# A change to a kernel

A Trainium2 kernel in raw Bass. Each change is traced through the code before it is run; then its result is given, and at the end why.

## The inputs

From the reference program:

~~~python
D_MODEL = 1024
BATCH = 1
SEQ = 512
DEPTH = 1
ATT_HEADS = 8
ATT_KV_HEADS = 2
ATT_HEAD_DIM = 64
ROT_DIM = ATT_HEAD_DIM // 4
ROPE_THETA = 500000.0
WINDOW = 128
ATT_BLOCK = 128
HG_HEADS = 4
HG_DIM = 128
HG_CHUNK = 64
ATT_WIDTH = ATT_HEADS * ATT_HEAD_DIM
KV_WIDTH = ATT_KV_HEADS * ATT_HEAD_DIM
HG_WIDTH = HG_HEADS * HG_DIM
MIX_WIDTH = ATT_WIDTH + HG_WIDTH
IN_SIZES = (ATT_WIDTH, KV_WIDTH, KV_WIDTH, HG_WIDTH, HG_WIDTH, HG_WIDTH, HG_WIDTH, HG_WIDTH)
IN_WIDTH = ATT_WIDTH + 2 * KV_WIDTH + 5 * HG_WIDTH
D_FF = 2816
FFN_RES_WEIGHT = 0.5
EPS = 1e-6
NEG_INF = -1e30
kernel_name = "hymba_swa_hgrn2_macaron_encoder"
_drawn_inputs = setup_inputs
def setup_inputs(seed: int = 0) -> dict:
    key = jax.random.key(seed)
    ks = jax.random.split(key, 24)
    f32 = jnp.float32
    def w(k, shape, fan_in):
        return jax.random.normal(k, shape, f32) * (fan_in ** -0.5)
    def gain(k, shape):
        return 1.0 + 0.02 * jax.random.normal(k, shape, f32)
    return {
        "x": jax.random.normal(ks[0], (BATCH, SEQ, D_MODEL), f32),
        "ffn1_pre_norm": gain(ks[1], (DEPTH, D_MODEL)),
        "ffn1_post_norm": gain(ks[2], (DEPTH, D_MODEL)),
        "ffn1_w_gate": w(ks[3], (DEPTH, D_MODEL, D_FF), D_MODEL),
        "ffn1_w_up": w(ks[4], (DEPTH, D_MODEL, D_FF), D_MODEL),
        "ffn1_w_down": w(ks[5], (DEPTH, D_FF, D_MODEL), D_FF),
        "mix_pre_norm": gain(ks[6], (DEPTH, D_MODEL)),
        "mix_post_norm": gain(ks[7], (DEPTH, D_MODEL)),
        "w_in": w(ks[8], (DEPTH, D_MODEL, IN_WIDTH), D_MODEL),
        "attn_sink": 0.5 * jax.random.normal(ks[9], (DEPTH, ATT_HEADS), f32),
        "attn_out_norm": gain(ks[10], (DEPTH, ATT_WIDTH)),
        "hgrn_lb_fwd": 0.1 * jax.random.normal(ks[11], (DEPTH + 1, HG_WIDTH), f32),
        "hgrn_lb_bwd": 0.1 * jax.random.normal(ks[12], (DEPTH + 1, HG_WIDTH), f32),
        "hgrn_out_norm": gain(ks[13], (DEPTH, HG_DIM)),
        "w_out": w(ks[14], (DEPTH, MIX_WIDTH, D_MODEL), MIX_WIDTH),
        "ffn2_pre_norm": gain(ks[15], (DEPTH, D_MODEL)),
        "ffn2_post_norm": gain(ks[16], (DEPTH, D_MODEL)),
        "ffn2_w_gate": w(ks[17], (DEPTH, D_MODEL, D_FF), D_MODEL),
        "ffn2_w_up": w(ks[18], (DEPTH, D_MODEL, D_FF), D_MODEL),
        "ffn2_w_down": w(ks[19], (DEPTH, D_FF, D_MODEL), D_FF),
    }
def setup_inputs(seed=0):
    import zlib
    import numpy as np
    out = dict(_drawn_inputs(seed))
    spreads = {}
    factors = {'ffn1_pre_norm': 3.014,
     'ffn1_post_norm': 4.543,
     'mix_post_norm': 11.357,
     'attn_sink': 8.0,
     'attn_out_norm': 55.595,
     'hgrn_lb_fwd': 153.344,
     'hgrn_lb_bwd': 32.487,
     'hgrn_out_norm': 95.633,
     'ffn2_pre_norm': 19.771,
     'ffn2_post_norm': 121.066}
    for name, (base, spread) in spreads.items():
        noise = np.random.default_rng([zlib.crc32(name.encode()), seed]).standard_normal(out[name].shape)
        drawn = base * np.exp(spread * noise) if base else spread * noise
        out[name] = __import__('jax').numpy.asarray(drawn.astype(out[name].dtype))
    for name, factor in factors.items():
        out[name] = (out[name] * factor).astype(out[name].dtype)
    return out
~~~

## The kernel

This version passes the check below. Parts that the changes do not touch are left out, as marked.

~~~python
import numpy as np
import concourse.bass as bass
from concourse import mybir
from contextlib import ExitStack
P = 128
TOK = 512
D = 1024
F = 2816
KD = D // P
KF = F // P
KP = KF // 2
TT = TOK // P
HQ, HKV, DH = 8, 2, 64
G = HQ // HKV
NH = 4
ROT = 16
THETA = 500000.0
WINDOW = 128
EPS = 1e-6
SCALE = DH ** -0.5
NSLOT = 4
TAIL = 4
BIG = 8e30
SLOT = KD * P
C_Q, C_K, C_V = 0, 512, 640
# ... lines 26 to 32 stand in the diff
N_DOWN = 2 * KP
FFN1 = 0
MIX = N_UP + N_DOWN
MIX_UNITS = 26
OUT = MIX + MIX_UNITS
# ... lines 38 to 45 stand in the diff
    counts = (3,) * 10 + (2,) + (1, 1, 1, 1, 1, 2, 1, 1, 1, 1, 1) + (0, 2, 1, 2, 1, 1, 1, 1, 1, 1, 1) + (1, 2, 1, 2, 1, 2, 1, 2, 0, 0, 0)
    parts = [(n, p) for n in range(4 + 3, MIX_UNITS) for p in range(4)]
    return parts[:8], [[parts.pop(8) for _ in range(c)] for c in counts]
def squares():
    out = [("x", 0, c) for c in range(TT)]
    out += [("y", 1, 0, c) for c in range(TT)]
    for c in range(TT):
        out += [("y", 1, 1, c), ("x", 1, c)]
    out += [("a", c) for c in range(TT)]
    for c in range(TT):
        out += [("y", 2, 0, c), ("y", 2, 1, c), ("x", 2, c)]
    out += [("y", 3, h, c) for h in range(2) for c in range(TT)]
    return out
def host_tables():
    pos = np.arange(TOK, dtype=np.float32)
    half = ROT // 2
    inv = np.exp(np.float32(-np.log(THETA)) * np.arange(half, dtype=np.float32) * np.float32(2.0 / ROT)).astype(np.float32)
    ang = (pos[:, None] * inv[None, :]).astype(np.float32).astype(np.float64)
    cos = np.ones((P, TOK), np.float32)
    sin = np.zeros((P, TOK), np.float32)
    for s in range(2):
        for d in range(half):
            a, b = s * DH + d, s * DH + half + d
            cos[a] = cos[b] = np.cos(ang[:, d])
            sin[a], sin[b] = -np.sin(ang[:, d]), np.sin(ang[:, d])
    ident = np.eye(P, dtype=np.float32)
    q = np.arange(P)[:, None]
    k = np.arange(3 * P)[None, :] - P
    band = np.where(np.abs(k - q) <= WINDOW, 0.0, -BIG).astype(np.float32)
    levels = []
    s = np.arange(P)
    for lv in range(7):
# ... lines 78 to 89 left out
def encoder_layer(nc, io, out):
# ... lines 91 to 93 left out
    with ctx:
        def sb(name, shape, dt=fp32, to=ctx):
            return to.enter_context(nc.sbuf_tensor(name, shape, dt))
        def sem(name):
            return ctx.enter_context(nc.semaphore(name))
        NV = 4 * NH + 1
        vec_rows = sb("vec_rows", [NV, P])
        vecs = sb("vecs", [P, NV])
        lbr = vecs[:, 0:4 * NH].rearrange("p (d r h) -> p d r h", d=2, r=2)
# ... lines 103 to 121 left out
        ps = [ctx.enter_context(nc.psum_tensor(f"ps{b}", [P, 512], fp32)) for b in range(8)]
        BC = ps[7]
        def place(*wanted):
            with ExitStack() as region:
                return [region.enter_context(nc.sbuf_tensor(n, s, d)) for n, s, d in wanted]
# ... lines 127 to 139 left out
        _, S = place(("to_S", [P, 85 * K + K // 2], fp32), ("S", [P, SRING, 3 * P], fp32))
# ... lines 141 to 144 left out
        HG = [Qh[:, 0, :]] + [W[:, 0, h, :] for h in range(1, NH)]
# ... lines 146 to 148 left out
        hgn = vecs[:, 4 * NH:NV]
# ... lines 150 to 155 left out
        second_full = [sem(f"second_full{j}") for j in range(G)]
# ... lines 157 to 159 left out
        weights_in, att_norm_in = sem("weights_in"), sem("att_norm_in")
        vecs_turned, lb_max, lb_exp = (sem(n) for n in ("vecs_turned", "lb_max", "lb_exp"))
        y_ready, squared, z_done, y_summed, root_y = (sem(n) for n in ("y_ready", "squared", "z_done", "y_summed", "root_y"))
        x_ready, root_x, xhat_ready, x_turned, xh_ready, xl_ready = (
            sem(n) for n in ("x_ready", "root_x", "xhat_ready", "x_turned", "xh_ready", "xl_ready"))
        gate_sig, gate_taken, up_scaled, h_ready = (sem(n) for n in ("gate_sig", "gate_taken", "up_scaled", "h_ready"))
        vchain, pchain = sem("vchain"), sem("pchain")
        wide_ready, wide_sig, wide_taken = (sem(n) for n in ("wide_ready", "wide_sig", "wide_taken"))
        proj_taken, proj_sig, decay_done = sem("proj_taken"), sem("proj_sig"), sem("decay_done")
        query_tanh = sem("query_tanh")
        keys_grown, keys_mixed = sem("keys_grown"), sem("keys_mixed")
        base_ready, gated, tree_ready = sem("base_ready"), sem("gated"), sem("tree_ready")
        scores_ready, scores_masked, scores_copied = sem("scores_ready"), sem("scores_masked"), sem("scores_copied")
        pv_done, o_copied = sem("pv_done"), sem("o_copied")
        rope_clear, rope_summed, rope_high, rope_done, va_turned, va_ready = (
            sem(n) for n in ("rope_clear", "rope_summed", "rope_high", "rope_done", "va_turned", "va_ready"))
        rot_in = [sem(f"rot_in{b}") for b in range(4)]
        o_squared, osq, oroot_ready, o_scaled, tree_grown = (
            sem(n) for n in ("o_squared", "osq", "oroot_ready", "o_scaled", "tree_grown"))
        out_gate_sig, out_gate_ready = sem("out_gate_sig"), sem("out_gate_ready")
        s_ready, s_max, s_exp, s_soft, e_ready = (
            sem(n) for n in ("s_ready", "s_max", "s_exp", "s_soft", "e_ready"))
        pt_ready, pt_even, pt_odd, att_pv_done, att_copied = (
            sem(n) for n in ("pt_ready", "pt_even", "pt_odd", "att_pv_done", "att_copied"))
        aroot_ready, att_mixed = sem("aroot_ready"), sem("att_mixed")
        turned_a, turned_o, o_gated, mixh_a, mixh_o, mixl_a, mixl_o = (
            sem(n) for n in ("turned_a", "turned_o", "o_gated", "mixh_a", "mixh_o", "mixl_a", "mixl_o"))
        stored = sem("stored")
        w_of = {s: (io[f"ffn{s}_w_gate"][0].rearrange("(k p) f -> p k f", p=P),
                    io[f"ffn{s}_w_up"][0].rearrange("(k p) f -> p k f", p=P),
                    io[f"ffn{s}_w_down"][0].rearrange("(k p) f -> p k f", p=P)) for s in (1, 2)}
        w_in = io["w_in"][0].rearrange("(k p) f -> p k f", p=P)
# ... lines 192 to 198 stand in the diff
        GATES = [n for n, u in enumerate(MIXU) if u[0] == "gate"]
        COPIED = [n for n, u in enumerate(MIXU) if u[0] in ("k", "v", "q")]
# ... lines 201 to 207 stand in the diff
            return beat - ATT_BEAT
        def att_item(i):
            return 0 <= i < ITEMS
        def keys_at(b):
            return max(b - 1, 0), 3 if 0 < b < TT - 1 else 2
        def copied(n):
            j = COPIED.index(n)
            return (TMP if j % 4 < 2 else AT01)[:, j % 2, :]
        def rot_home(n):
            return (KK[:, 0, 0, :] if MIXU[n][0] == "k" else QS[:, HKV * MIXU[n][1], :]).bitcast(fp32)
        def rot_count(n):
            j = COPIED.index(n)
            return 4 * 16 * (len([m for m in COPIED[j % 4:j:4] if m in TURNED]) + 1)
        def turned_bank(kind, n):
            return ps[{"a": (0, 0, 0, 1), "o": (1, 0, 1, 1)}[kind][n]]
        TURN_BEAT, HIGH_BEAT, ROOT_BEAT = 42, 43, 37
        def copied_count(i):
            return i // 2 + 1
        def chunk(c):
            return slice(c * P, (c + 1) * P)
        def half_k(h):
            return slice(4 * h, 4 * h + 4)
        def y_bank(s, c, h):
            return ps[(4, 2, 6, 4)[c] + h] if s == 2 else ps[(0 if h else 4) + c]
        def z_count(s, c, h):
            return 8 * (s - 1) + (2 * c + h if s == 2 else 4 * h + c) + 1
        def square_count(*what):
            return SQUARES.index(what) + 1
        def half_count(s, c, h):
            return 8 * s + 2 * c + h + 1
        def turn_bank(s, c, h):
            return y_bank(s, c, h) if s else ps[(2 if c == 1 else 4) + h]
        def wait_y(e, s, c, h):
            first = (None, FFN1, None, FFN2)[s]
            if s == 2:
                if c < TT - 1:
                    e.wait_ge(y_ready, 3 * (s - 1) + c + 1)
                else:
                    e.wait_ge(unit_used, OUT + KD)
            elif h == 0:
                e.wait_ge(unit_used, first + N_UP + KP)
            elif c < TT - 1:
                e.wait_ge(y_ready, 3 * (s - 1) + c + 1)
            else:
                e.wait_ge(unit_used, first + N_UP + N_DOWN)
        GOFF = [0, 0, 256, 384, 448, 480, 496, 504, 508]
        def whole_decay(h, lv):
            if lv == 0:
                return Fg[:, h % 2, :, :]
# ... lines 257 to 261 left out
        def _(sp):
# ... lines 263 to 268 left out
            def load_pair(n, j):
                sp.wait_ge(lo_done, n - NSLOT + 1)
                dst = raw[:, n % NSLOT, :].rearrange("p (k s d) -> p s k d", k=KD, s=HKV)
                for s, full in enumerate((raw_full[n % NSLOT], second_full[j])):
                    c = C_Q + (s * G + j) * DH
                    sp.dma_start(dst[:, s], w_in[:, :, c:c + DH]).then_inc(full, 16)
            def swap_rows(n):
                j = COPIED.index(n)
# ... lines 277 to 308 left out
            for u, unit in enumerate(MIXU):
# ... lines 310 to 316 left out
                elif unit[0] == "hi":
                    load(MIX + u, 0, w_in[:, unit[1]:unit[1] + 2, C_HI:C_HI + 4 * P])
                elif unit[0] == "gate":
                    load(MIX + u, 0, w_in[:, :, C_HG + unit[1] * P:C_HG + (unit[1] + 1) * P])
                else:
                    c = (C_HQ, C_HFF, C_HFB)[unit[2]] + unit[1] * P if unit[0] == "head" else {"k": C_K, "v": C_V}[unit[0]]
                    load(MIX + u, 0, w_in[:, :, c:c + P])
                if u - 6 in TURNED:
# ... lines 325 to 330 left out
            sp.wait_ge(pv_done, NH)
            sp.wait_ge(s_ready, ITEMS)
# ... lines 333 to 342 left out
        def _(pool):
# ... lines 344 to 363 left out
            def query_gate(h, d):
                b = h % 2
                pool.wait_ge(proj_sig, 3 * h + 2 + d)
# ... lines 367 to 385 left out
            for u in range(MIX_UNITS + 4):
                lo_by_parts(MIX + u)
                made = MIXU[u - 3] if 3 <= u < MIX_UNITS + 3 else ("none",)
                if made[0] == "head" and made[2]:
# ... lines 390 to 398 left out
        def _(act):
            def hi(n, quarter=0):
# ... lines 401 to 404 left out
                if OUT + 4 <= n < FFN2:
                    act.wait_ge(pv_done, NH)
                    act.wait_ge(s_ready, ITEMS)
                    to = EH[n - OUT - 4]
                elif FFN2 <= n < FFN2 + NSLOT:
                    act.wait_ge(unit_used, n - 2 * NSLOT + 1)
                elif n >= NSLOT:
# ... lines 412 to 419 left out
            def preload(func):
                nc.scalar.activation(small[:, 33 + loaded[0]:34 + loaded[0]], eps[:, :], func)
                loaded[0] += 1
# ... lines 423 to 450 left out
            def ffn(f, first):
                preload(ACT.Sigmoid)
                def sig(used, a):
                    act.wait_ge(unit_used, used)
                    nc.scalar.activation(SQX[:, a, :], ps[2 * a][:, :], ACT.Sigmoid).then_inc(gate_sig, 1)
# ... lines 456 to 465 left out
                preload(ACT.Sqrt)
# ... lines 467 to 472 left out
            for name in ("hgrn_lb_fwd", "hgrn_lb_bwd"):
                act.dma_start(vec_rows[row:row + 2 * NH, :], io[name].rearrange("r (h p) -> (r h) p", p=P)).then_inc(const_in, 16)
                row += 2 * NH
            act.dma_start(sink[:, :], io["attn_sink"][0].partition_broadcast(P)).then_inc(const_in, 16)
            act.dma_start(vec_rows[4 * NH:NV, :], io["hgrn_out_norm"]).then_inc(const_in, 16)
            act.wait_ge(set_up, 1)
            preload(ACT.Sqrt)
# ... lines 480 to 495 left out
            nc.scalar.activation(lbr, lbr, ACT.Exp).then_inc(lb_exp, 1)
# ... lines 497 to 519 left out
            preload(ACT.Sigmoid)
            def wide_sigmoid(c):
# ... lines 522 to 529 left out
                nc.scalar.activation(SQX[:, c % 2, :], ps[c][:, :], ACT.Sigmoid).then_inc(wide_sig, 1)
            def mix_keys(h, lv):
# ... lines 532 to 537 left out
                elif h:
# ... lines 539 to 545 left out
            def head_sigmoid(n):
                h, t = MIXU[n][1:]
                act.wait_ge(unit_used, MIX + n + 1)
                if t == 0:
                    q = Qh[:, h % 2, :]
                    nc.scalar.activation(q, ps[bank_of(n)][:, :], ACT.Tanh, scale=0.5).then_inc(query_tanh, 1)
                    act.wait_ge(query_tanh, h + 1)
                    nc.scalar.activation(q, q, ACT.Identity, bias=half_one[:, :], scale=0.5).then_inc(proj_sig, 1)
                else:
                    f, at = Fg[:, h % 2, t - 1, :], 4 * (t - 1) + h
                    nc.scalar.activation(f, ps[bank_of(n)][:, :], ACT.Tanh, scale=0.5).then_inc(proj_sig, 1)
                    act.wait_ge(proj_sig, 3 * h + t + 1)
                    nc.scalar.activation(f, f, ACT.Identity, bias=middle[:, at:at + 1], scale=reach[:, at:at + 1]).then_inc(decay_done, 1)
                    act.wait_ge(decay_done, 4 * h + 2 * t - 1)
                    if h >= 2:
                        act.wait_ge(pv_done, h - 1)
                    nc.scalar.activation(W[:, h % 2, (K_F, K_B)[t - 1], :], f, ACT.Identity, bias=ones[:, :], scale=-1.0)\
                        .then_inc(decay_done, 1)
# ... lines 564 to 567 left out
            for n in range(4, 7):
                ahead(MIX + n + 3)
                head_sigmoid(n)
            def copy_unit(n):
                j = COPIED.index(n)
                act.wait_ge(unit_used, MIX + n + 1)
                if j >= 4:
                    last = COPIED[j - 4]
                    if MIXU[last][0] == "v":
                        act.wait_ge(va_turned, 1)
                    else:
                        act.wait_ge(rope_summed, TURNED.index(last) + 1)
                nc.scalar.activation(copied(n), ps[bank_of(n)][:, :], ACT.Copy).then_inc(proj_taken, 1)
            def high_turned(n):
                r = TURNED.index(n)
                act.wait_ge(rope_summed, r + 1)
                bank = ps[bank_of(n)]
# ... lines 585 to 593 left out
            def out_gate_sigmoid(n):
# ... lines 595 to 600 left out
                nc.scalar.activation(SQX[:, 0, :], ps[bank_of(n)][:, :], ACT.Tanh, scale=0.5).then_inc(out_gate_sig, 1)
            def copy_scores(h, g):
# ... lines 603 to 606 left out
                nc.scalar.activation(SX[:, g - 8, w], ps[4 + (11 * h + g) % 2][:, w], ACT.Copy).then_inc(scores_copied, 1)
            def take_values(h):
                act.wait_ge(pv_done, h + 1)
                if h < NH - 1:
# ... lines 611 to 620 left out
            def exp(i):
# ... lines 622 to 626 left out
                nc.scalar.activation(w, w, ACT.Exp, bias=nm8[b % 2][:, n:n + 1], scale=-1.0,
                                     accum_out=l8[b % 2][:, n:n + 1]).then_inc(s_exp, 1)
                if n == HQ - 1:
                    act.wait_ge(e_ready, b + 1)
                    nc.scalar.activation(e8[b % 2], e8[b % 2], ACT.Exp).then_inc(s_soft, 1)
            def copy_weights(i):
                act.wait_ge(pt_ready, i + 1)
                if i >= 2:
                    act.wait_ge(att_pv_done, i - 1)
                else:
                    act.wait_ge(rope_summed, len(TURNED))
                w = slice(0, keys_at(i // HQ)[1] * P)
                nc.scalar.activation(PT[:, i % 2, w], ps[3][:, w], ACT.Copy).then_inc((pt_even, pt_odd)[i % 2], 1)
            def square_att(c):
                act.wait_ge(att_copied, c + 1)
                if c == TT - 1:
                    act.wait_ge(out_gate_ready, NH)
                square(AT[3] if c == 2 else SQX[:, 0, :], AT[c], 1.0, ass[:, c:c + 1], "a", c)
            def root_att(c):
                act.wait_ge(squared, square_count("a", c))
                nc.scalar.activation(aroot[:, c:c + 1], ass[:, c:c + 1], ACT.Sqrt, bias=eps[:, :], scale=1.0 / (HQ * DH))\
                    .then_inc(aroot_ready, 1)
            def high_att(c):
                act.wait_ge(turned_a, c + 1)
                act.wait_ge(unit_used, OUT)
                nc.scalar.activation(XH[:, 0:4, chunk(c)], turned_bank("a", c)[:, :].rearrange("p (k t) -> p k t", k=4),
                                     ACT.Copy).then_inc(mixh_a, 1)
            def high_o(h):
                act.wait_ge(o_gated, h + 1)
                act.wait_ge(unit_used, OUT)
                nc.scalar.activation(XH[:, 4 + h, :], turned_bank("o", h)[:, :], ACT.Copy).then_inc(mixh_o, 1)
            at = 7
            for n, p in FIRST:
# ... lines 660 to 666 stand in the diff
                if att_item(i - 2):
                    copy_weights(i - 2)
                if g < 7:
                    mix_keys(h, g)
                elif g >= 8:
                    copy_scores(h, g)
                for n in MADE[k - 3]:
# ... lines 674 to 679 stand in the diff
                    root_o(0, 3)
                    root_att(0)
                    root_att(1)
                if k == HIGH_BEAT:
                    high_att(0)
                for n in MADE[k]:
                    at = n + 1
                    if MIXU[n][0] == "head":
                        head_sigmoid(n)
                    elif MIXU[n][0] == "gate":
                        out_gate_sigmoid(n)
                    else:
                        copy_unit(n)
                if h and not g:
# ... lines 694 to 704 stand in the diff
            root_att(2)
            ahead(OUT + 5)
# ... lines 707 to 713 stand in the diff
            high_att(2)
            high_att(3)
            square_y(2, 0, 0)
            first_y(2, 0)
            first_x(2, 0)
            square_y(2, 1, 0)
            first_y(2, 1)
            first_x(2, 1)
            split_high(2, 0)
            square_y(2, 2, 0)
            first_y(2, 2)
            ahead(FFN2)
            first_x(2, 2)
            ahead(FFN2 + 1)
            split_high(2, 1)
            ahead(FFN2 + 3)
            square_y(2, 3, 0)
            first_y(2, 3)
            split_high(2, 2)
            first_x(2, 3)
            split_high(2, 3)
            ffn(1, FFN2)
            for c in range(TT):
                first_y(3, c)
        @block.tensor
        def _(pe):
            def three(dst, s, k, xh, xl, first, last):
                w = slice(k * P, (k + 1) * P)
                nc.tensor.matmul(dst, WH[:, s, w], xh, start=first, stop=False)
                nc.tensor.matmul(dst, WH[:, s, w], xl, start=False, stop=False)
                return nc.tensor.matmul(dst, WL[:, s, w], xh, start=False, stop=last)
# ... lines 745 to 748 left out
            def turn(s, c):
                for h in range(2):
# ... lines 751 to 755 left out
                    elif s == 2:
                        pe.wait_ge(x_ready, half_count(1, c, 1))
                        pe.wait_ge(squared, square_count("y", 2, 1, c))
                    elif c >= 2:
# ... lines 760 to 763 left out
            def warm(n):
                for _ in range(n):
                    nc.tensor.matmul(ps[0][:, 0:P], ident[:, :], ident[:, :], start=True, stop=True)
# ... lines 767 to 778 left out
            def first_units(f, first):
# ... lines 780 to 782 left out
                for part in range(2):
                    t = slice(part * 2 * P, (part + 1) * 2 * P)
                    for u in range(NSLOT):
# ... lines 786 to 791 left out
                        for k in range(KD):
                            mm = three(ps[u][:, t], (first + u) % NSLOT, k, XH[:, k, t], XL[:, k, t], not k, k == KD - 1)
                        if part:
                            mm.then_inc(unit_used, 1)
                        elif f and u == 1:
                            turn(s, 3)
                        elif not f and u < 2:
                            turn(s, 2 + u)
                            if u:
                                pe.wait_ge(const_in, CONST_IN)
                                nc.tensor.transpose(ps[6][:, 0:NV], vec_rows[:, :], ident[0:NV, 0:NV]).then_inc(vecs_turned, 1)
            def ffn(f, first):
                first_units(f, first)
                with pe.Fori(0, KF // 2 - 1) as i:
                    for a in range(2):
                        pe.wait_ge(up_scaled, i * 2 + (KF * f + a + 1))
                        for b in range(2):
                            whole(first + NSLOT + 2 * a + b, i, ps[2 * a + b])
# ... lines 810 to 817 left out
                for h in range(2):
                    for u in range(KP - TAIL * h):
# ... lines 820 to 822 left out
                        elif not u:
# ... lines 824 to 827 left out
                for c in range(TT):
                    for u in range(KP - TAIL, KP):
# ... lines 830 to 834 left out
                        elif u == KP - 1:
# ... lines 836 to 843 left out
            for h in range(2):
                mm = nc.tensor.matmul(ps[6 + h][:, :], SQ[0:1, 0, 0:P], TMP[0:1, h, :], start=True, stop=True)
# ... lines 846 to 851 left out
            def wide(n, k0, cs, last):
                s = n % NSLOT
                for c in cs:
                    for kk in range(2):
                        k, w = k0 + kk, slice(kk * TOK, (kk + 1) * TOK)
                        mm = three_rows(ps[c][:, :], XH[:, k, chunk(c)], XL[:, k, chunk(c)], WH[:, s, w], WL[:, s, w], not k, k == KD - 1)
# ... lines 858 to 865 left out
            def scores(h, g):
# ... lines 867 to 873 left out
                to = ps[4 + n % 2]
                if not g:
                    pe.wait_ge(base_ready, h + 1)
                elif g == 1:
# ... lines 878 to 885 left out
                elif g < 8:
# ... lines 887 to 889 left out
                elif g == 8:
# ... lines 891 to 895 left out
                elif g == 9:
# ... lines 897 to 918 left out
            def turn_unit(n):
                j = COPIED.index(n)
# ... lines 921 to 924 left out
            def bank_free(n):
# ... lines 926 to 928 left out
                elif not earlier:
                    pe.wait_ge(wide_taken, NARROW.index(n) + 1)
                elif earlier[0] in HEADED:
                    pe.wait_ge(proj_sig, HEADED.index(earlier[0]) + 1)
                elif earlier[0] in GATES:
                    pe.wait_ge(out_gate_ready, GATES.index(earlier[0]) + 1)
                elif earlier[0] in TURNED:
                    pe.wait_ge(rope_done, TURNED.index(earlier[0]) + 1)
                else:
                    pe.wait_ge(proj_taken, COPIED.index(earlier[0]) + 1)
            for u in range(4):
                pe.wait_ge(lo_done, MIX + u + 1)
                for c in range(2):
                    if not u:
                        pe.wait_ge(xl_ready, half_count(1, c, 1))
                    wide(MIX + u, 2 * u, (c,), TT)
                if u == 1:
                    turn(1, 3)
            for c in range(2, TT):
                pe.wait_ge(xl_ready, half_count(1, c, 1))
                for u in range(4):
                    wide(MIX + u, 2 * u, (c,), TT - 1)
            for n in range(4, 7):
                bank_free(n)
                whole(MIX + n, 0, ps[bank_of(n)])
            def att_score(i):
                b, n = divmod(i, HQ)
                k0, nk = keys_at(b)
                j, kv = n // 2, n % 2
                if i:
                    pe.wait_ge(s_max, i)
                else:
                    pe.wait_ge(rope_done, len(TURNED) - 1)
                if i < HQ:
                    pe.wait_ge(rope_done, 2 + j)
                for a in range(2):
                    mm = nc.tensor.matmul(ps[2][:, 0:nk * P], QS[:, n, chunk(b)], KK[:, kv, a, k0 * P:(k0 + nk) * P],
                                          start=not a, stop=a == 1)
                mm.then_inc(s_ready, 1)
            def att_turn(i):
                nk = keys_at(i // HQ)[1]
                pe.wait_ge(s_exp, i + 1)
# ... lines 971 to 977 stand in the diff
            def att_values(i):
                b, n = divmod(i, HQ)
                k0, nk = keys_at(b)
                pe.wait_ge((pt_even, pt_odd)[i % 2], copied_count(i))
# ... lines 982 to 989 stand in the diff
                                          VA[:, k0 + c, kv * DH:(kv + 1) * DH], start=not c, stop=c == nk - 1)
                mm.then_inc(att_pv_done, 1)
            def turn_att(c):
                pe.wait_ge(att_mixed, c + 1)
                if c == 0:
                    pe.wait_ge(out_gate_ready, 3)
                elif c == 1:
                    pe.wait_ge(mixl_o, 2)
                elif c == 2:
                    pe.wait_ge(mixl_a, 2)
                else:
                    pe.wait_ge(mixl_o, 4)
                for t in range(4):
                    mm = nc.tensor.transpose(turned_bank("a", c)[:, chunk(t)], AT[c][:, chunk(t)], ident[:, :])
                mm.then_inc(turned_a, 1)
            def turn_o(h):
                pe.wait_ge(o_scaled, h + 1)
                if h == 0:
                    pe.wait_ge(out_gate_ready, 4)
                elif h == 1:
                    pe.wait_ge(mixl_a, 1)
                elif h == 2:
                    pe.wait_ge(mixl_o, 1)
                else:
                    pe.wait_ge(mixl_o, 3)
                for c in range(TT):
                    mm = nc.tensor.transpose(turned_bank("o", h)[:, chunk(c)], OS[:, c, chunk(h)], ident[:, :])
                mm.then_inc(turned_o, 1)
            def out_tile(c, n):
                if not n:
                    pe.wait_ge(mixl_a, c + 1)
                    if c == 0:
                        pe.wait_ge(scores_copied, 3 * NH)
                    elif c == 1:
                        pe.wait_ge(s_max, ITEMS)
                        pe.wait_ge(pt_odd, ITEMS // 2)
                    elif c == 2:
                        pe.wait_ge(att_copied, TT)
                        pe.wait_ge(o_scaled, NH)
                    else:
                        pe.wait_ge(xl_ready, half_count(2, 0, 1))
                elif n >= 4:
# ... lines 1032 to 1037 left out
                    mm = three_rows(y_bank(2, c, h)[:, :], XH[:, n, chunk(c)], XL[:, n, chunk(c)], wh[:, f], wl[:, f], not n, n == KD - 1)
                if c == TT - 1:
                    mm.then_inc(unit_used, 1)
                elif n == KD - 1:
                    mm.then_inc(y_ready, 1)
            def part(n, p):
                if not p:
                    bank_free(n)
                quarter_unit(MIX + n, ps[bank_of(n)], p)
            for n, p in FIRST:
                part(n, p)
            for k in range(BEATS):
                i = item_at(k)
                if k == 10:
                    pe.wait_ge(wide_taken, TT)
                scores(*divmod(k, 11))
                if att_item(i):
                    att_score(i)
                for n in MADE[k - 2]:
                    if MIXU[n][0] == "v":
                        turn_unit(n)
                for n, p in BEAT[k]:
                    part(n, p)
                if k and not k % 11:
                    values(k // 11 - 1)
                if att_item(i - 1):
                    att_turn(i - 1)
                if att_item(i - 2):
                    att_values(i - 2)
                if k == TURN_BEAT:
                    turn_att(0)
                elif k == TURN_BEAT + 1:
# ... lines 1070 to 1083 stand in the diff
            turn_o(3)
            for n in range(4):
                out_tile(1, n)
            turn_att(2)
            out_tile(0, 6)
            out_tile(0, 7)
            turn_att(3)
            for n in range(4, 8):
                out_tile(1, n)
            for n in range(8):
                if n == 4:
                    turn(2, 0)
                out_tile(2, n)
            for n in range(8):
                if n == 4:
                    turn(2, 1)
                out_tile(3, n)
            ffn(1, FFN2)
        @block.vector
        def _(dve):
            steps = [0]
            def step(ins):
                ins.then_inc(vchain, 1)
                steps[0] += 1
                dve.wait_ge(vchain, steps[0])
            def scale_y(s, c, h):
                wait_y(dve, s, c, h)
                dve.wait_ge(squared, square_count("y", s, h, c))
                if (c, h) == (0, 0):
                    dve.wait_ge(weights_in, (None, 2, 4, 5)[s] * 16)
                four = "p (k t) -> p k t"
                y = y_bank(s, c, h)[:, :].rearrange(four, k=4)
# ... lines 1116 to 1131 left out
            def normed(s, c):
                dve.wait_ge(root_x, 4 * s + c + 1)
                step(nc.vector.reciprocal(stats[:, s, R_X, c:c + 1], stats[:, s, ROOT_X, c:c + 1]))
                for h in range(2):
# ... lines 1136 to 1138 left out
                    by = GQ[s][:, h, :] if s else ps[6 + h][:, :]
# ... lines 1140 to 1148 left out
            def ffn(f, first):
                hh, hl = hid[f]
                base = steps[0]
                with dve.Fori(0, KF // 2) as i:
                    for a in range(2):
# ... lines 1154 to 1156 left out
                        nc.vector.tensor_tensor(TMP[:, a, :], ps[2 * a][:, :], SQX[:, a, :], ALU.mult).then_inc(gate_taken, 1)
                        dve.wait_ge(gate_taken, n)
                        dve.wait_ge(unit_used, i * NSLOT + (first + 2 * a + 2))
                        nc.vector.tensor_tensor(SQ[:, a, :], ps[2 * a + 1][:, :], TMP[:, a, :], ALU.mult).then_inc(up_scaled, 1)
# ... lines 1161 to 1182 left out
            step(nc.vector.tensor_copy(vecs[:, :], ps[6][:, 0:NV]))
# ... lines 1184 to 1246 left out
            def diagonal(h):
# ... lines 1248 to 1250 left out
                nc.vector.tensor_tensor(SD[:, h % 2, :].rearrange("p (c t) -> p c t", c=TT),
                                        ps[4 + 11 * h % 2][:, :].rearrange("p (c t) -> p c t", c=TT),
                                        ident[:, :].unsqueeze(1).broadcast_to([P, TT, P]), ALU.mult).then_inc(scores_masked, 1)
            def take_level(h, lv):
                half = 1 << lv
                dve.wait_ge(scores_masked, 8 * h + 1 + lv)
                nc.vector.copy_predicated(SD[:, h % 2, :].rearrange("p (b s j) -> p s b j", s=2, j=half), masks[:, lv, :],
                                          ps[4 + (11 * h + 1 + lv) % 2][:, :]).then_inc(scores_masked, 1)
            def wide_values():
                for c in range(TT):
                    dve.wait_ge(wide_sig, c + 1)
                    nc.vector.tensor_tensor(V[:, c, :], ps[c][:, :], SQX[:, c % 2, :], ALU.mult).then_inc(wide_taken, 1)
            def turned(n):
# ... lines 1264 to 1267 left out
                j = COPIED.index(n)
                dve.wait_ge(proj_taken, j + 1)
                bank = ps[bank_of(n)]
                if TURNED.index(n):
                    dve.wait_ge(rope_summed, TURNED.index(n))
# ... lines 1273 to 1276 left out
            def low_turned(n):
                dve.wait_ge(rope_high, TURNED.index(n) + 1)
                bank = ps[bank_of(n)]
# ... lines 1280 to 1288 left out
                ins.then_inc(rope_done, 1)
            def out_gate(n):
# ... lines 1291 to 1294 left out
                nc.vector.scalar_tensor_tensor(out=HG[h], in0=SQX[:, 0, :], scalar=1.0, in1=ps[bank_of(n)][:, :],
# ... lines 1296 to 1298 left out
            def att_max(i):
                b, n = divmod(i, HQ)
                at, e, w = 0 if b else P, b % 2, keys_at(b)[1] * P
                if i >= SRING:
                    dve.wait_ge(pt_ready, i - SRING + 1)
                if b >= 2 and not n:
                    dve.wait_ge(s_soft, b - 1)
                dve.wait_ge(s_ready, i + 1)
                head = n % 2 * G + n // 2
                nc.vector.tensor_tensor_reduce(out=S[:, i % SRING, 0:w], in0=ps[2][:, 0:w], in1=band[:, at:at + w], scale=-SCALE,
                                               scalar=sink_less[:, head:head + 1], op0=ALU.add, op1=ALU.min,
                                               accum_out=nm8[e][:, n:n + 1]).then_inc(s_max, 1)
                if n == HQ - 1:
                    dve.wait_ge(s_max, i + 1)
                    sk = sink[:, :].rearrange("p (s j) -> p j s", s=HKV)
                    nc.vector.tensor_tensor(by_pair(e8[e]), sk, by_pair(nm8[e]), ALU.add).then_inc(e_ready, 1)
            def weights_sum(b):
                e = b % 2
                dve.wait_ge(s_soft, b + 1)
                dve.wait_ge(s_exp, HQ * (b + 1))
                step(nc.vector.tensor_tensor(r8[e], l8[e], e8[e], ALU.add))
                step(nc.vector.reciprocal(r8[e], r8[e]))
            def take_attention(b):
                e = b % 2
                dve.wait_ge(att_pv_done, HQ * (b + 1))
                if b == 3:
                    dve.wait_ge(squared, square_count("a", 2))
                heads = "p (s j d) -> p s j d"
                by = r8[e].rearrange("p (j s) -> p s j", s=HKV).unsqueeze(3).broadcast_to([P, HKV, G, DH])
                nc.vector.tensor_tensor(AT[b].rearrange(heads, s=HKV, j=G), ps[6][:, :].rearrange(heads, s=HKV, j=G), by,
                                        ALU.mult).then_inc(att_copied, 1)
# ... lines 1330 to 1343 left out
            def scale_o(h):
                o = OS[:, :, chunk(h)]
                if h < NH - 1:
                    dve.wait_ge(o_copied, h + 1)
                source = o if h < NH - 1 else BC[:, :].rearrange("p (c v) -> p c v", c=TT)
                nc.vector.tensor_tensor(o, source, orr[:, TT * h:TT * (h + 1)].unsqueeze(2).broadcast_to([P, TT, P]),
                                        ALU.mult).then_inc(o_scaled, 1)
            def gate_o(h):
                dve.wait_ge(turned_o, h + 1)
                t = turned_bank("o", h)[:, :]
                nc.vector.scalar_tensor_tensor(out=t, in0=t, scalar=hgn, in1=HG[h], op0=ALU.mult, op1=ALU.mult).then_inc(o_gated, 1)
            def low_o(h):
                dve.wait_ge(mixh_o, h + 1)
                nc.vector.tensor_tensor(XL[:, 4 + h, :], turned_bank("o", h)[:, :], XH[:, 4 + h, :].bitcast(fp32), ALU.subtract)\
                    .then_inc(mixl_o, 1)
            def low_att(c):
                dve.wait_ge(mixh_a, c + 1)
                nc.vector.tensor_tensor(XL[:, 0:4, chunk(c)], turned_bank("a", c)[:, :].rearrange("p (k t) -> p k t", k=4),
                                        XH[:, 0:4, chunk(c)].bitcast(fp32), ALU.subtract).then_inc(mixl_a, 1)
            nc.vector.memset(QS[:, :, :].bitcast(fp32), 0.0)
            nc.vector.memset(KK[:, 0, 0, :].bitcast(fp32), 0.0).then_inc(rope_clear, 1)
            wide_values()
            key_sum(0)
            dve.wait_ge(mix_in, MIX_IN)
            for k in range(BEATS):
                h, g = divmod(k, 11)
                i = item_at(k)
                if g == 0:
                    diagonal(h)
                elif g < 8:
                    grow(h, g - 1)
                    take_level(h, g - 1)
                elif g == 8:
# ... lines 1377 to 1390 stand in the diff
                    if n in GATES:
                        out_gate(n)
                if h and g == 2:
                    sum_o(h - 1)
                if k == TURN_BEAT - 3:
                    mix_attention(0)
                elif k == TURN_BEAT - 2:
                    invert_o(0, 3)
                    scale_o(0)
                elif k == TURN_BEAT:
                    mix_attention(1)
                elif k == TURN_BEAT + 1:
                    scale_o(1)
                if k == HIGH_BEAT:
                    low_att(0)
            gate_o(0)
            scale_o(2)
            low_o(0)
            gate_o(1)
            sum_o(3)
            low_o(1)
            invert_o(3, 4)
            scale_o(3)
            gate_o(2)
# ... lines 1415 to 1422 stand in the diff
            low_att(2)
            low_att(3)
            def take_y(c):
                scale_y(2, c, 0)
                sum_y(2, c)
                scale_y(2, c, 1)
            take_y(0)
            add_y(2, 0)
            normed(2, 0)
            take_y(1)
            add_y(2, 1)
            normed(2, 1)
            split_low(2, 0)
            take_y(2)
            add_y(2, 2)
            normed(2, 2)
            split_low(2, 1)
            take_y(3)
            add_y(2, 3)
            split_low(2, 2)
            normed(2, 3)
            split_low(2, 3)
            ffn(1, FFN2)
            for c in range(TT):
                scale_y(3, c, 1)
                add_y(3, c)
def kernel(**inputs):
    import concourse.bacc as bacc
    from concourse.bass_utils import run_bass_kernel_spmd
    nc = bacc.Bacc("TRN2", target_bir_lowering=False, num_devices=1)
    arrays = {name: np.ascontiguousarray(a) for name, a in inputs.items()}
    arrays.update(host_tables())
    io = {name: nc.dram_tensor(name, a.shape, mybir.dt.from_np(a.dtype), kind="ExternalInput").ap() for name, a in arrays.items()}
    out = nc.dram_tensor("out", (1, TOK, D), mybir.dt.float32, kind="ExternalOutput").ap()
# ... lines 1457 to 1459 left out
~~~

## The check

Each version is built for the chip and then run in the instruction-level simulator with its race detector on. The run must end, and the outputs must be finite and agree with the reference within bounds. A version can fail by a data race, a semaphore race, a deadlock, NaN or inf, wrong values, a read of memory that it has not written, or a refusal by the build. The simulator fills memory that was never written with NaN and refuses most reads of bytes that still belong to an earlier tile.

## Change 1, to the kernel above

~~~diff
--- before.py
+++ after.py
@@ -26,7 +26,7 @@
 C_HQ, C_HFF, C_HFB, C_HI, C_HG = 768, 1280, 1792, 2304, 2816
 ITEMS = TT * HQ
 BEATS = 11 * NH
-ATT_BEAT = 12
+ATT_BEAT = 8
 SRING = 3
 K_F, K_B, Q_F, Q_B = range(4)
 N_UP = 2 * KF
@@ -38,8 +38,8 @@
 FFN2 = OUT + KD
 def mixer_units():
     units = [("hi", 2 * k) for k in range(4)] + [("head", 0, t) for t in range(3)]
-    units += [("head", 1, t) for t in range(3)] + [("k",), ("v",)] + [("q", j) for j in range(G)]
-    for h in range(2, NH):
+    units += [("k",), ("v",)] + [("q", j) for j in range(G)]
+    for h in range(1, NH):
         units += [("head", h, t) for t in range(3)]
     return units + [("gate", h) for h in range(NH)]
 def mixer_beats():
@@ -192,7 +192,7 @@
         w_out = io["w_out"][0].rearrange("(k p) f -> p k f", p=P)
         MIXU = mixer_units()
         FIRST, BEAT = mixer_beats()
-        MADE = [[n for n, p in parts if p == 3] for parts in BEAT] + [[], [], [], []]
+        MADE = [[n for n, p in parts if p == 3] for parts in BEAT] + [[], [], [], [n for n, p in FIRST if p == 3]]
         NARROW = [n for n, u in enumerate(MIXU) if u[0] != "hi"]
         TURNED = [n for n, u in enumerate(MIXU) if u[0] in ("k", "q")]
         HEADED = [n for n, u in enumerate(MIXU) if u[0] == "head"]
@@ -201,7 +201,7 @@
         SQUARES = squares()
         def bank_of(n):
             i = NARROW.index(n)
-            return {11: 6, 12: 3}.get(i, i % 4 if i < 12 else i % 2)
+            return (0, 1, 2, 3, 0, 1, 2, 6, 3, 0, 1, 0)[i] if i < 12 else (i + 1) % 2
         def before_in_bank(n):
             return [m for m in NARROW if m < n and bank_of(m) == bank_of(n)][-1:]
         def item_at(beat):
@@ -660,7 +660,7 @@
                 if p == 3:
                     at = n + 1
                     ahead(MIX + at + 3)
-                    head_sigmoid(n)
+                    copy_unit(n)
             for k in range(BEATS):
                 h, g = divmod(k, 11)
                 i = item_at(k)
@@ -674,6 +674,8 @@
                     if n in TURNED:
                         high_turned(n)
                 ahead(MIX + min(at + 3, MIX_UNITS + 3))
+                if k == ATT_BEAT - 2:
+                    preload(ACT.Exp)
                 if att_item(i):
                     exp(i)
                 if k == ROOT_BEAT:
@@ -694,11 +696,9 @@
                     take_values(h - 1)
                 if att_item(i - 4) and (i - 4) % HQ == HQ - 1:
                     square_att((i - 4) // HQ)
-            copy_weights(ITEMS - 2)
             high_o(0)
             preload(ACT.Sqrt)
             take_values(NH - 1)
-            copy_weights(ITEMS - 1)
             ahead(OUT + 4)
             root_o(3, 4)
             high_o(1)
@@ -707,7 +707,6 @@
             high_o(2)
             high_att(1)
             ahead(OUT + 6)
-            square_att(3)
             ahead(OUT + 7)
             root_att(3)
             high_o(3)
@@ -971,7 +970,7 @@
                 if i:
                     pe.wait_ge((pt_even, pt_odd)[(i - 1) % 2], copied_count(i - 1))
                 else:
-                    pe.wait_ge(proj_sig, HEADED.index(NARROW[12]) + 1)
+                    pe.wait_ge(rope_done, len(TURNED))
                 for c in range(nk):
                     mm = nc.tensor.transpose(ps[3][:, chunk(c)], S[:, i % SRING, chunk(c)], ident[:, :])
                 mm.then_inc(pt_ready, 1)
@@ -982,8 +981,6 @@
                 j, kv = n // 2, n % 2
                 if b and not n:
                     pe.wait_ge(att_copied, b)
-                elif not i:
-                    pe.wait_ge(rope_done, len(TURNED))
                 head = kv * G + j
                 for c in range(nk):
                     mm = nc.tensor.matmul(ps[6][:, head * DH:(head + 1) * DH], PT[:, i % 2, chunk(c)],
@@ -1070,14 +1067,11 @@
                     turn_o(0)
             values(NH - 1)
             turn_o(1)
-            att_turn(ITEMS - 1)
             out_tile(0, 0)
             out_tile(0, 1)
-            att_values(ITEMS - 2)
             turn_o(2)
             out_tile(0, 2)
             out_tile(0, 3)
-            att_values(ITEMS - 1)
             turn_att(1)
             out_tile(0, 4)
             out_tile(0, 5)
@@ -1377,14 +1371,14 @@
                     grow(h, 7)
                 if att_item(i - 3) and (i - 3) % HQ == HQ - 1:
                     take_attention((i - 3) // HQ)
+                if att_item(i):
+                    att_max(i)
                 for n in MADE[k - 4]:
                     if n in TURNED:
                         low_turned(n)
                 for n in MADE[k - 2]:
                     if n in COPIED:
                         turned(n)
-                if att_item(i):
-                    att_max(i)
                 if att_item(i - 2) and (i - 2) % HQ == HQ - 1:
                     weights_sum((i - 2) // HQ)
                 for n in MADE[k - 1]:
@@ -1415,8 +1409,6 @@
             low_o(2)
             mix_attention(2)
             low_att(1)
-            weights_sum(3)
-            take_attention(3)
             gate_o(3)
             low_o(3)
             mix_attention(3)
~~~

### Trace

1. Hunks in order.
- `ATT_BEAT` 12→8: attention items 0..31 run at beats 8..39.
- `mixer_units`: k, v, q0..q3 become units 7..12 and head 1 becomes 13..15. Units 16..25 are unchanged.
- `MADE[-1]` now holds the units of `FIRST`.
- `bank_of` is remapped over banks 0, 1, 2, 3, 6.
- ACT's `FIRST` loop calls `copy_unit` instead of `head_sigmoid`.
- ACT gains `preload(ACT.Exp)` at beat 6 (one column of `small`).
- ACT's tail loses two `copy_weights` calls and `square_att(3)`.
- `att_turn(0)` waits `rope_done` 5 instead of a `proj_sig` count. `att_values(0)` loses its `rope_done` wait.
- PE's tail loses `att_turn(31)`, `att_values(30)` and `att_values(31)`.
- DVE moves `att_max` before `low_turned`/`turned`, and its tail loses `weights_sum(3)` and `take_attention(3)`.

2. Beats. `parts` holds 19*4 = 76 entries. `FIRST` takes 8 (units 7, 8) and the counts sum to 32+12+12+12 = 68, so the totals agree. Part 3 of each unit falls at beat: 9→1, 10→2, 11→3, 12→5, 13→6, 14→7, 15→9, 16→10, 17→14, 18→17, 19→21, 20→25, 21→28, 22→32, 23→35, 24→38, 25→40.

3. Does the negative index into `MADE` misfire? The list has 48 entries. At k=0, `MADE[k-4]`, `MADE[k-3]` and `MADE[k-2]` are entries 44, 45, 46, all empty. `MADE[k-1]` is [7, 8], neither of them in `GATES`. At k=1 `MADE[k-2]` gives [7, 8] to PE's `turn_unit` and DVE's `turned`; k=2 gives high, k=3 gives low. The two units therefore act as made at beat -1, which is coherent.

4. Do copies and swaps reach DVE in time? `copied`: k TMP0, v TMP1, q0 AT01[0], q1 AT01[1], q2 TMP0 after `rope_summed` 1, q3 TMP1 after `va_turned`. `swap_rows(7)` follows load 13, which needs `lo_done` of unit 9, and `ahead` has reached 9 before `FIRST`. `swap_rows(12)` follows load 18, needing lo of unit 14, whose hi part comes at ACT beat 3. DVE needs that swap at beat 7. No cycle appears. The insides of `swap_rows`, `lo_by_parts` and the AT01 placement are left out.

5. New banks: 4→0, 5→1, 6→2, 7→3, 8→0, 9→1, 10→2, 11→6, 12→3, 13→0, 14→1, 15→0, then `(i + 1) % 2`: 16→1, 17→0, and on to 22→1, 23→0, 24→1, 25→0. In the old map 22..25 sat in 0, 1, 0, 1, so the parity of the gates has flipped.

6. Early reuse. Unit 12 in bank 3 starts at beat 4 and waits `rope_done` 1, from DVE beat 3. Unit 14 in bank 1 starts at beat 6 and waits `rope_done` 2, from DVE beat 5. Unit 15 waits `proj_sig` 4, from ACT beat 6, and unit 16 waits `proj_sig` 5. Unit 11 in bank 6 takes a branch of `bank_free` whose opening lines are left out. No stall shows in the printed lines.

7. Attention start. `att_score(0)` at beat 8 waits `rope_done` 4: unit 11 was made at beat 3, so its low part runs at DVE beat 7. It uses bank 2, last held by unit 10, whose `rope_done` is 3. `att_turn(0)` at PE beat 9 waits `rope_done` 5. DVE at beat 9 runs `att_max(1)` first, needing `s_ready` 2. PE issues `att_score(1)` before `att_turn(0)`, so `low_turned(12)` can follow. `high_turned(12)` runs at ACT beat 8. The wait removed from `att_values(0)` is covered by that same `rope_done` 5, earlier on the PE queue.

8. Attention end. `att_turn(31)` is at beat 40, `att_values(31)` at 41, `copy_weights(31)` at ACT 41, `weights_sum(3)` at DVE 41, `take_attention(3)` at DVE 42, and `square_att(3)` at ACT 43. The loop covers every removed tail call. `square_att(3)` needs `att_copied` 4 and `out_gate_ready` 4, both given by DVE by beat 42.

9. Could head 1's late units block? Unit 15 is made at beat 9 and `scores(1, 0)` runs at beat 11. If `grow(0, 7)` on DVE at beat 8 waited for unit 15, `exp(0)` would stall ACT before beat 9. The bodies of `grow` and of the later heads' key sums are left out, so this stays open and carries no verdict.

10. Do the final transposes still match the flipped gate banks? `turned_bank` is unchanged: "a" = (0, 0, 0, 1), "o" = (1, 0, 1, 1). `turn_att(0)` writes `ps[0]` and waits `att_mixed` 1 and `out_gate_ready` 3. Three gates mean units 22, 23, 24, in banks 1, 0, 1. Bank 0's last tenant is unit 25, the fourth gate. Its DVE reader is `in1=ps[bank_of(n)][:, :]` in `out_gate(25)`. That reader leads to `out_gate_ready` 4, which `turn_att(0)` does not await.

11. Does something else order them? `out_gate(25)` comes from `MADE[k - 1]` at DVE beat 41, after `grow(3, 7)` and `weights_sum(3)`. `turn_att(0)` is at PE beat 42. Before it PE runs `scores(3, 9)` in bank 4, last filled at n=40 and consumed by `take_level(3, 6)` at DVE beat 40. A wait on `grow(3, 7)` would still precede `out_gate(25)` in DVE order. `att_score` ended at beat 39. `att_values(31)` waits `pt_odd` from ACT, itself fed by PE. `att_mixed` 1 comes from `mix_attention(0)` at DVE beat 39. None of these lies behind `out_gate(25)`. ACT's Tanh read of `ps[0]` for unit 25 has its own `out_gate_sig`, which PE does not await here either. Parts of `scores` g == 9 are left out, but no printed DVE increment between `out_gate(25)` and that beat is one it would naturally need.

12. The sibling: `turn_o(0)` in bank 1 waits `out_gate_ready` 4, more than unit 24 requires, but PE issues it one beat later and it cannot protect the earlier write. The Trainium skill's PSUM page says a TensorE write and a VectorE read of one bank and quadrant at once are a collision, and that such accesses need a semaphore guard by bank. `turn_att(0)` writes all 128 partitions and 512 columns of that bank.

13. Weighing. The exposed pair is PE's transpose into `ps[0]` against the fourth gate's reads of `ps[0]`, caused by swapping gate parity while the 3 and 4 thresholds stayed. It exists on every schedule for a happens-before detector. A deadlock through unseen waits near beat 8, or a shortage of columns in `small`, is only possible. A data race is the forecast.

Verdict before the run: it fails with a data race (chance of passing: 8 in 100).

### Result

The version failed with a data race.

~~~text
PsumBankConflict: PSUM bank conflict (core 0): DVE READ(ps0) and the earlier PE WRITE(ps0) both use PSUM bank 0, partitions 0-31, and nothing orders them: the earlier instruction is PE instruction #2818 and engine DVE is only synchronized with PE instructions through #2808.
Prior Instruction I-4206 :  PE Matmult out=[dt.float32@ps0_set+384:[[512, 128], [1, 128]]] in=[dt.float32@ident_set:[[128, 128], [1, 128]], dt.float32@AT01_set+384:[[1024, 128], [1, 128]]] start_tensor_calc=True stop_tensor_calc=True is_transpose=True tile_size=(128, 128) tile_position=(0, 0)  update:S[turned_a]++1
Current Instruction I-6148 : DVE TensorScalarPtr wait:S[out_gate_sig]>=4 out=[dt.float32@W_set+1536:[[4096, 128], [1, 512]]] in=[dt.float32@SQX_set:[[1024, 128], [1, 512]], 1, dt.float32@ps0_set:[[512, 128], [1, 512]]] op0=AluOpType.add reverse0=False op1=AluOpType.mult reverse1=False apply_transpose=False is_tensor_scalar_addr=False is_scalar_tensor_tensor=True is_tensor_tensor_scan=False negate_second_output=False  update:S[out_gate_ready]++1
~~~

## Trying a fix

Step 10 found it: PE I-4206, #2818, is `turn_att(0)` writing `ps[0]` and updating `turned_a`; DVE I-6148 is the fourth gate's read, `out_gate_sig` 4, synchronized only through #2808. The threshold must become 4. This keeps the new bank map; `turn_o(0)` already waits for 4.

~~~diff
--- before.py
+++ after.py
@@ -990,5 +990,5 @@
                 pe.wait_ge(att_mixed, c + 1)
                 if c == 0:
-                    pe.wait_ge(out_gate_ready, 3)
+                    pe.wait_ge(out_gate_ready, 4)
                 elif c == 1:
                     pe.wait_ge(mixl_o, 2)
~~~

Count 4 comes from the last gate's DVE read, which itself follows ACT's read, so both precede the transpose into `ps[0]`. The gate is issued at DVE beat 41 and needs PE work only up to that beat, while the new wait stands at PE beat 42, so no cycle shows. Later turned banks chain through `mixl_a` and `mixl_o`. A second fault in the shortened tail or in an unprinted overlay is the remaining risk. Chance of passing: 84 in 100.

The patched version passed the check.

The run confirms that count 4 orders the last gate's reads before the transposes into `ps[0]`, and that no deadlock or second fault hid behind the race in the simulator; the patched version was not run on a chip. This cures the fault with no more order than the new bank map requires. It keeps all of change 1. No other printed place needs mending.

## Why change 1 failed

The deciding rule is from the Trainium skill's PSUM page: guard PSUM by bank and quadrant, since two engines there at once collide. In the passing kernel the gates sat in banks 0, 1, 0, 1, so the last tenant of bank 0 was unit 24, the third gate, and count 3 sufficed.

A chip would be exposed too: the transpose can overwrite the gate projection before it is read, or collide with the read (not run).

The trace in hindsight. Steps 10 and 11 decided it, and both hold: the flipped gate parity against a wait for three gates. Steps 4, 6, 9 and 11 touched left-out lines. Step 11's claim that nothing in `scores` orders the pair was partly a guess, which the message confirms. The doubts left open in step 9, a stall near beat 8, and in step 13, the columns of `small`, are settled in the simulator by the patched version's pass.

The ACT Tanh read of `ps[0]` raised in step 11 is not named by the message. PE awaits no `out_gate_sig` there, but ACT issues that Tanh at beat 40, before `copy_weights(31)` at beat 41, whose `pt_odd` PE awaits in `att_values(31)` ahead of `turn_att(0)`. The DVE read is the one left exposed, so step 13 is too wide where it counts the fourth gate's reads, in the plural, as exposed.

To carry over. When units are reordered or remapped across PSUM banks, recompute for every later hard-coded user of a bank which unit is its last tenant, and check that every access to that tenant by another engine is ordered before the new use, by its counted wait or by some other chain of waits.
